# A change to a kernel

A Trainium2 kernel in raw Bass. Each change is traced through the code before it is run; then its result is given, and at the end why.

## The inputs

From the reference program:

~~~python
D_MODEL = 1024
BATCH = 1
SEQ = 512
DEPTH = 2
DEC_BATCH = 1
DEC_SEQ = 32
PAST_LEN = 1024
CHUNK = 64
N_EVEN = (DEPTH + 1) // 2
N_ODD = DEPTH // 2
EPS = 1e-6
A_CHUNK = 128
A_WIDTH = D_MODEL // 2
A_HEADS = 4
A_GROUP = A_WIDTH // A_HEADS
B_HEAD_DIM = 64
B_Q_HEADS = (D_MODEL // 2) // B_HEAD_DIM
B_KV_HEADS = 2
B_GROUPS = B_Q_HEADS // B_KV_HEADS
B_WINDOW = 128
B_WIN_CHUNKS = B_WINDOW // CHUNK
B_QW = B_Q_HEADS * B_HEAD_DIM
B_KW = B_KV_HEADS * B_HEAD_DIM
ROPE_DIMS = B_HEAD_DIM // 4
ROPE_THETA = 500000.0
AB_IN = 2 * A_WIDTH + B_QW + 2 * B_KW
AB_OUT = A_WIDTH + B_QW
C_WINDOWS = (2, 4, 8, 16)
C_GROUPS = len(C_WINDOWS)
C_GROUP = D_MODEL // C_GROUPS
C_HIST = max(C_WINDOWS) - 1
D_FF = -(-8 * D_MODEL // (3 * 256)) * 256
kernel_name = 'hybrid_streaming_encoder_step'
_drawn_inputs = setup_inputs
def setup_inputs(seed: int = 0) -> dict:
    key = jax.random.key(seed)
    ks = jax.random.split(key, 18)
    f32 = jnp.float32
    nrm = lambda k, shape, s: jax.random.normal(k, shape, f32) * s
    return {
        'x_prompt': nrm(ks[0], (BATCH, SEQ, D_MODEL), 1.0),
        'x_sample': nrm(ks[1], (DEC_BATCH, DEC_SEQ, D_MODEL), 1.0),
        'cache_b_k': nrm(ks[2], (N_EVEN, DEC_BATCH, B_WINDOW, B_KV_HEADS, B_HEAD_DIM), 1.0),
        'cache_b_v': nrm(ks[3], (N_EVEN, DEC_BATCH, B_WINDOW, B_KV_HEADS, B_HEAD_DIM), 1.0),
        'state_c_pool': nrm(ks[4], (N_ODD, DEC_BATCH, C_HIST, D_MODEL), 1.0),
        'norm_g': 1.0 + nrm(ks[5], (DEPTH, 4, D_MODEL), 0.05),
        'ab_w_in': nrm(ks[6], (N_EVEN, D_MODEL, AB_IN), D_MODEL ** -0.5),
        'a_ln_g': 1.0 + nrm(ks[7], (N_EVEN, A_WIDTH), 0.05),
        'a_ln_b': nrm(ks[8], (N_EVEN, A_WIDTH), 0.02),
        'a_ws': nrm(ks[9], (N_EVEN, A_HEADS, A_CHUNK, A_CHUNK), A_CHUNK ** -0.5),
        'a_bs': 1.0 + nrm(ks[10], (N_EVEN, A_HEADS, A_CHUNK), 0.05),
        'b_sinks': nrm(ks[11], (N_EVEN, B_Q_HEADS), 0.5),
        'ab_w_out': nrm(ks[12], (N_EVEN, AB_OUT, D_MODEL), AB_OUT ** -0.5),
        'c_w': nrm(ks[13], (N_ODD, C_GROUPS, C_GROUP, C_GROUP), C_GROUP ** -0.5),
        'c_scale': 1.0 + nrm(ks[14], (N_ODD, D_MODEL), 0.05),
        'ffn_w_in': nrm(ks[15], (DEPTH, D_MODEL, 2 * D_FF), D_MODEL ** -0.5),
        'ffn_w_out': nrm(ks[16], (DEPTH, D_FF, D_MODEL), D_FF ** -0.5),
    }
def setup_inputs(seed=0):
    import zlib
    import numpy as np
    out = dict(_drawn_inputs(seed))
    spreads = {}
    factors = {'a_ln_b': 2.956, 'b_sinks': 8.0}
    for name, (base, spread) in spreads.items():
        noise = np.random.default_rng([zlib.crc32(name.encode()), seed]).standard_normal(out[name].shape)
        drawn = base * np.exp(spread * noise) if base else spread * noise
        out[name] = __import__('jax').numpy.asarray(drawn.astype(out[name].dtype))
    for name, factor in factors.items():
        out[name] = (out[name] * factor).astype(out[name].dtype)
    return out
~~~

## The kernel

This version passes the check below. Parts that the changes do not touch are left out, as marked.

~~~python
from contextlib import ExitStack
import concourse.bass as bass
import numpy as np
from concourse import mybir
F32 = mybir.dt.float32
F32R = mybir.dt.float32r
ACT = mybir.ActivationFunctionType
ALU = mybir.AluOpType
AX = mybir.AxisListType
P = 128
D = 1024
KC = D // P
SEQ, DEC, PAST = 512, 32, 1024
TOK = SEQ + DEC
CUT = 2 * P
DFF = 2816
FC = DFF // P
CHUNK = 64
NCH = SEQ // CHUNK
HD = 64
AW = 512
AH = 4
NQ, NKV = 8, 2
ROPE, THETA = 16, 500000.0
WIN = 128
HIST = 15
POOLS = (2, 4, 8, 16)
EPS = 1e-6
MASKED = -1e30
SCALE = HD ** -0.5
TILES = [(t * P, P) for t in range(SEQ // P)] + [(SEQ, DEC)]
NT = len(TILES)
STEP = P - HIST
POOL_TILES = [(t * STEP, min(P, TOK - t * STEP)) for t in range(-(-SEQ // STEP))]
POOL_OUT = [(t0 + (HIST if t0 else 0), t0 + n) for t0, n in POOL_TILES]
TAIL, TAIL_SEQ = POOL_TILES[-1][1], SEQ - POOL_TILES[-1][0]
TAIL_OUT = TOK - POOL_OUT[-1][0]
POOL_AT = 512 - POOL_OUT[-1][0]
assert len(POOL_TILES) == NT and TAIL + HIST <= P
PIECES = ((0, 6), (6, 12), (12, 17), (17, 22))
MIXER_STORES = (5, 7)
U_STEPS = (3, 3, 2, 3, 3, 2, 3, 3, 2, 4, 4)
U_THROUGH = (2, 5, 8)
GATE_BANKS = (0, 2, 4, 0)
OUT_STEPS = [(d, None) for d in range(4)] + [(d, b) for b in range(2) for d in range(4, KC)]
OUT_BANKS = (2, 4, 0)
NORM_POST = (1, 4, 7, 10)
Z_BEFORE = (0, len(OUT_STEPS), len(OUT_STEPS) + KC + 1, len(OUT_STEPS) + 3 * KC + 1)
H_BEFORE = (0, 2 * KC, 4 * KC, 6 * KC)
X_FFN, X_POOL = (KC, 4 * KC), 3 * KC
POOL_BANKS = ((4, 5), (0, 1, 2, 3))
SUM_AT, SPREAD_AT = (0, 0), (3, 3)
FILL_ROPE, FILL_GATE, FILL_X, FILL_SUM, FILL_DIAG, FILL_BAND = 20, 5, ((9, 9), (20, 9)), 5, 4, 13
U_IN = 0
U_OUT = U_IN + 14
U_FI = (U_OUT + KC, U_OUT + KC + 2 * FC + 4 * KC + 2)
U_FO = (U_FI[0] + 2 * FC, U_FI[1] + 2 * FC)
U_C = U_FO[0] + 4 * KC
U_END = U_FO[1] + 4 * KC
NRAW, NSPLIT = 2, 4
assert U_C + 2 == U_FI[1]
UNIT = 8 * P
def unit_columns(m):
    for base in U_FO:
        if base <= m < base + 4 * KC:
            a, b = PIECES[(m - base) % 4]
            return (b - a) * P
    return UNIT
def unit_dmas(m):
    if U_IN + 6 <= m < U_IN + 10:
        return 2
    return 3 if U_OUT <= m < U_FI[0] else 1
def loaded(m):
    return 16 * sum(unit_dmas(j) for j in range(m % NRAW, m + 1, NRAW))
def shape_constants():
    pos = np.concatenate([np.arange(SEQ), PAST + np.arange(DEC)]).astype(np.float32)
    inv = np.float32(THETA) ** (-np.arange(ROPE // 2, dtype=np.float32) * np.float32(2.0) / np.float32(ROPE))
    ang = (pos[:, None] * inv.astype(np.float32)[None, :]).astype(np.float32)
    cos, sin = np.ones((P, TOK), np.float32), np.zeros((P, TOK), np.float32)
    for p in range(P):
        d = p % HD
        if d < ROPE:
            cos[p] = np.cos(ang[:, d % (ROPE // 2)])
            sin[p] = np.sin(ang[:, d % (ROPE // 2)]) * (-1.0 if d < ROPE // 2 else 1.0)
    return np.concatenate([np.eye(P, dtype=np.float32), cos, sin, pooling_matrices()], axis=1)
# ... lines 86 to 100 left out
def build(nc, x_prompt, x_sample, cache_k, cache_v, state, norm_g, ab_w_in, ln_g, ln_b, a_ws, a_bs, b_sinks,
          ab_w_out, c_w, c_scale, ffn_w_in, ffn_w_out, constants,
          y_p, y_s, bk_p, bv_p, cp_p, bk_s, bv_s, cp_s, av_s):
    with ExitStack() as ctx:
        def sb(name, shape, dt=F32, scope=ctx):
            return scope.enter_context(nc.sbuf_tensor(name, shape, dt))
        def sem(name):
            return ctx.enter_context(nc.semaphore(name))
        ps = ctx.enter_context(nc.psum_tensor("ps", [P, 8 * 512], F32))
        def flat(b, c0, n, p=P):
            return ps[0:p, b * 512 + c0:b * 512 + c0 + n]
        def pair(b):
            return flat(b, 512 - CUT, TOK)
        def part(bank, b):
            return flat(bank + 1, 0, TOK - CUT) if b else flat(bank, 512 - CUT, CUT)
        def width(b):
            return TOK - CUT if b else CUT
        def frames(b):
            return slice(CUT, TOK) if b else slice(0, CUT)
        h = sb("h", [P, KC, TOK])
        xhi = sb("xhi", [P, KC, TOK], F32R)
        with ExitStack() as used:
            xlo = sb("xlo", [P, KC, TOK], F32R, used)
# ... lines 124 to 128 left out
        r_pre = sb("r_pre", [P, TOK])
# ... lines 130 to 141 left out
        def gain(layer, j, k):
            c = (layer * 4 + j) * KC + k
            return gains[:, c:c + 1]
        def scale_c(k):
            return gains[:, 64 + k:65 + k]
# ... lines 147 to 150 left out
            u_raw = ab_sb("u_raw", [P, AH, TOK])
# ... lines 152 to 156 left out
            q_r = ab_sb("q_r", [P, 4 * TOK])
            k_r = ab_sb("k_r", [P, TOK])
# ... lines 159 to 161 left out
            k_s = ab_sb("k_s", [P, P])
# ... lines 163 to 200 left out
        w_hi, w_lo, w_used = sem("w_hi"), sem("w_lo"), sem("w_used")
# ... lines 202 to 214 left out
        half_scaled = sem("half_scaled")
        h_added, h_squared, pre_added = sem("h_added"), sem("h_squared"), sem("pre_added")
        x_hi, x_lo = sem("x_hi"), sem("x_lo")
        va_gelu, va_stats, va_bn, ln_rms_ready = sem("va_gelu"), sem("va_stats"), sem("va_bn"), sem("ln_rms_ready")
        ln_rstd_ready, va_normed, va_scaled, va_ready = sem("ln_rstd_ready"), sem("va_normed"), sem("va_scaled"), sem("va_ready")
        v_evacuated, rope_swapped, rope_sined, rope_cosined = sem("v_evacuated"), sem("rope_swapped"), sem("rope_sined"), sem("rope_cosined")
        rope_done, k_s_ready, k_turned, k_out_ready = sem("rope_done"), sem("k_s_ready"), sem("k_turned"), sem("k_out_ready")
        gate_done, gate_biased, sinks_ready = sem("gate_done"), sem("gate_biased"), sem("sinks_ready")
        scored, s_masked, topped, peaked = sem("scored"), sem("s_masked"), sem("topped"), sem("peaked")
        shifted, sink_shifted, exp_done, summed = sem("shifted"), sem("sink_shifted"), sem("exp_done"), sem("summed")
        den_ready, rden_ready, p_ready = sem("den_ready"), sem("rden_ready"), sem("p_ready")
        p_turned, p_t_ready, pv_done, att_hi, att_lo = sem("p_turned"), sem("p_t_ready"), sem("pv_done"), sem("att_hi"), sem("att_lo")
        u_evacuated, u_gelu, ya_ready, ya_hi, ya_lo = sem("u_evacuated"), sem("u_gelu"), sem("ya_ready"), sem("ya_hi"), sem("ya_lo")
        ya_last, v_copied, v_turned, v_ready, rope_scaled = sem("ya_last"), sem("v_copied"), sem("v_turned"), sem("v_ready"), sem("rope_scaled")
        gu_scaled, silu_done, m_ready, m_hi, m_lo = sem("gu_scaled"), sem("silu_done"), sem("m_ready"), sem("m_hi"), sem("m_lo")
        diag_ready, h_turned, h_tok_ready = sem("diag_ready"), sem("h_turned"), sem("h_tok_ready")
        band_dve, band_act, pooled, pool_out_ready = sem("band_dve"), sem("band_act"), sem("pooled"), sem("pool_out_ready")
        pool_done, out_half_done, ffn_half_done = sem("pool_done"), sem("out_half_done"), sem("ffn_half_done")
        z_squared = sem("z_squared")
        y_turned, y_ready_act, y_ready_dve = sem("y_turned"), sem("y_ready_act"), sem("y_ready_dve")
        y_stored, out_stored = sem("y_stored"), sem("out_stored")
        def spreads(n):
            return n + 1 if n < 6 else n
        def h_first_wait(engine, k):
            engine.wait_ge(h_first_odd if k % 2 else h_first_even, k // 2 + 1)
        block = ctx.enter_context(nc.Block())
        @block.sync
        def _(sp):
            rows = ab_w_in[0].rearrange("(k p) n -> p k n", p=P)
            out_rows = ab_w_out[0]
            def raw_free(m):
                if m >= NRAW:
                    sp.wait_ge(w_lo, m - NRAW + 1)
            def tiles(m, n=UNIT):
                return raw[:, m % NRAW, 0:n]
# ... lines 250 to 288 left out
            def load_ffn(layer):
# ... lines 290 to 300 left out
                with sp.Fori(0, KC // 2) as i:
                    for j in range(8):
# ... lines 303 to 306 left out
                        sp.dma_start(tiles(m, (b - a) * P).rearrange("p (c n) -> p c n", n=P),
                                     w_out[:, a:b, bass.ds(col, P)]).then_inc(w_loaded[m % NRAW], 16)
            load_ffn(0)
            for j in range(2):
# ... lines 311 to 333 left out
        def _(pe):
            def product(out, wh, wl, xh, xl, first, last):
                pe.matmul(out, wh, xh, start=first, stop=False)
                pe.matmul(out, wh, xl, start=False, stop=False)
                return pe.matmul(out, wl, xh, start=False, stop=last)
            def one_half(bank, b, m, tile, hi, lo, k, first, last):
                s = m % NSPLIT
                wh, wl = whi[:, s, tile * P:(tile + 1) * P], wlo[:, s, tile * P:(tile + 1) * P]
                return product(part(bank, b), wh, wl, hi[:, k, frames(b)], lo[:, k, frames(b)], first, last)
            def both_halves(bank, m, tile, hi, lo, k, first, last):
                for b in range(2):
                    mm = one_half(bank, b, m, tile, hi, lo, k, first, last)
                return mm
            def fill(n, bank, c0=384):
                for _ in range(n):
                    pe.matmul(flat(bank, c0, P), ident[:, :], ident[:, :], start=True, stop=True)
            def sum_squares_half(n, b):
                for t, c in enumerate((CUT, CUT + P, TOK - P) if b else (0, P)):
                    mm = pe.matmul(flat(6, 3 * b + t, 1), acc_post[:, c:c + P], ones[:, :], start=True, stop=True)
                mm.then_inc(sum_ready, 1)
            def spread_half(n, b):
                pe.wait_ge(rstd_ready, n + 1)
                for t, w in enumerate((P, P, TOK - CUT - 2 * P) if b else (P, P)):
                    lhs, rhs = rstd[:, 3 * b + t:3 * b + t + 1].broadcast_to([P, P]), ident[:, P - w:P]
                    mm = pe.matmul(flat(6, P + t * P, w), lhs, rhs, start=True, stop=True)
                mm.then_inc(rstd_spread, 1)
            def sum_squares(n, acc):
                for t in range(NT):
                    c, w = POOL_TILES[t] if n == 6 else (t * P if t < NT - 1 else TOK - P, P)
                    mm = pe.matmul(flat(6, t, 1, w), acc[:, c:c + w], ones[:, :], start=True, stop=True)
                mm.then_inc(sum_ready, 1)
            def spread(n):
                pe.wait_ge(rstd_ready, n + 1)
                for t, (t0, w) in enumerate(TILES):
                    if n == 0:
                        lhs, rhs = rstd[0:w, t:t + 1].broadcast_to([w, P]), ident[0:w, 0:w]
                    else:
                        lhs, rhs = rstd[:, t:t + 1].broadcast_to([P, P]), ident[:, P - w:P]
                    mm = pe.matmul(flat(6, P + t0, w), lhs, rhs, start=True, stop=True)
                mm.then_inc(rstd_spread, 1)
# ... lines 374 to 388 left out
            for j in range(4):
# ... lines 390 to 393 left out
                for t, (t0, n) in enumerate(TILES):
                    for c in range(2):
                        k = 2 * j + c
                        mm = product(flat(t, 0, AW, n), xhi[:, k, t0:t0 + n], xlo[:, k, t0:t0 + n],
                                     whi[:, s, c * AW:(c + 1) * AW], wlo[:, s, c * AW:(c + 1) * AW],
                                     k == 0, k == KC - 1)
                mm.then_inc(w_used, 1)
            h_first_wait(pe, 7)
            spread(0)
            m = U_IN + 4
            pe.wait_ge(w_lo, m + 1)
            for b in range(2):
                if b:
                    pe.wait_ge(va_gelu, 1)
                for k in range(KC):
                    mm = one_half((5, -1)[b], b, m, k, xhi, xlo, k, k == 0, k == KC - 1)
            mm.then_inc(w_used, 1)
            def gate(a):
                if a < 3:
                    pe.wait_ge(rope_cosined, a + 2)
                else:
                    pe.wait_ge(gate_biased, 1)
                for t, (t0, n) in enumerate(TILES):
                    mm = pe.matmul(flat(GATE_BANKS[a], t0, n), va[0:n, t, a * P:(a + 1) * P], wm_t[0:n, a, 0:n],
                                   start=True, stop=True)
                mm.then_inc(gate_done, 1)
            for r, bank in enumerate((6, 0, 2, 4, 6)):
# ... lines 421 to 439 left out
                if r == 3:
                    pe.wait_ge(rope_cosined, 1)
                    pe.wait_ge(rope_done, 1)
                    pe.transpose(flat(6, 0, P), k_r[:, SEQ - P:SEQ], ident[:, :])
                    pe.transpose(flat(6, P, P, DEC), k_r[:, SEQ:TOK], ident[:, :]).then_inc(k_turned, 1)
                    fill(FILL_ROPE, 7)
                    pe.wait_ge(wm_ready, 1)
                    pe.wait_ge(kc_ready, 1)
                if r == 4:
                    pe.wait_ge(rope_cosined, 1)
                    pe.wait_ge(k_out_ready, 1)
                for k in range(KC):
                    mm = both_halves(bank, m, k, xhi, xlo, k, k == 0, k == KC - 1)
                mm.then_inc(w_used, 1)
                if r == 3:
                    pe.wait_ge(va_ready, NT)
                    gate(0)
                    gate(1)
            gate(2)
            gate(3)
            def scores(c):
                bank = 2 + 2 * (c % 2)
                if c == 0:
                    pe.wait_ge(gate_biased, 2)
                    fill(FILL_GATE, bank)
                    pe.wait_ge(rope_done, 5)
                if c == 1:
                    pe.wait_ge(gate_biased, 3)
                if c >= 2:
                    pe.wait_ge(shifted, NKV * (c - 1))
                if c == NCH:
                    pe.wait_ge(k_s_ready, 1)
                    pe.wait_ge(kc_ready, 1)
                    for g in range(NKV):
                        r = slice(g * HD, (g + 1) * HD)
                        mm = pe.matmul(flat(bank + g, 0, P), q_r[r, 4 * SEQ:4 * TOK], k_s[r, :], start=True, stop=True)
                else:
                    for g in range(NKV):
                        r = slice(g * HD, (g + 1) * HD)
                        for j in range(2):
                            col = j * P
                            lhs = q_r[r, 4 * CHUNK * c + j * P:4 * CHUNK * c + (j + 1) * P]
                            if c % 2:
                                mm = pe.matmul(flat(bank + g, col, P), lhs, k_r[r, (c - 1) * CHUNK:(c + 1) * CHUNK],
                                               start=True, stop=True)
                                continue
                            mm = pe.matmul(flat(bank + g, col, CHUNK), lhs, k_r[r, c * CHUNK:(c + 1) * CHUNK],
                                           start=True, stop=True)
                            if c:
                                mm = pe.matmul(flat(bank + g, col + CHUNK, CHUNK), lhs, k_r[r, (c - 1) * CHUNK:c * CHUNK],
                                               start=True, stop=True)
                mm.then_inc(scored, 1)
            def turn_probs(c):
                if c == 0:
                    pe.wait_ge(rope_cosined, 5)
                else:
                    pe.wait_ge(p_t_ready, c)
                pe.wait_ge(p_ready, c + 1)
                w = CHUNK if c == 0 else P
                for j in range(2 if c == NCH else 4):
                    mm = pe.transpose(flat(6, j * P, P, w), s_sb[:, c % 2, j * P:j * P + w], ident[:, :])
                mm.then_inc(p_turned, 1)
            def weigh_values(c):
                pe.wait_ge(p_t_ready, c + 1)
                if c >= 1:
                    pe.wait_ge(att_lo, c)
                if c == 0:
                    pe.wait_ge(v_ready, 2)
                    pe.wait_ge(v_evacuated, 2)
                if c == NCH:
                    pe.wait_ge(vc_loaded, 16)
                    pe.wait_ge(set_gaps, 1)
                w = CHUNK if c == 0 else P
                for g in range(NKV):
                    cols = slice(g * HD, (g + 1) * HD)
                    v = v_s[:, cols] if c == NCH else v_t[:, c // 2, cols] if c % 2 else v_even[0:w, c // 2, cols]
                    n = P if c == NCH else 2 * P
                    mm = pe.matmul(ps[g * HD:(g + 1) * HD, 7 * 512:7 * 512 + n], v, p_t[0:w, g * n:(g + 1) * n],
                                   start=True, stop=True)
                mm.then_inc(pv_done, 1)
            def u_step(n):
                t, k = divmod(n, KC)
                m = U_IN + 10 + t
                if k == 0:
                    pe.wait_ge(w_lo, m + 1)
                    if t == 0:
                        pe.wait_ge(gate_biased, 4)
                    else:
                        pe.wait_ge(u_evacuated, t)
                mm = both_halves(0, m, k, xhi, xlo, k, k == 0, k == KC - 1)
                if k == KC - 1:
                    mm.then_inc(w_used, 1)
            for i in range(NCH + 3):
                if i <= NCH:
                    scores(i)
                if i == NCH + 2:
                    weigh_values(NCH)
                for n in range(sum(U_STEPS[:i]), sum(U_STEPS[:i + 1])):
                    u_step(n)
                if 1 <= i <= NCH + 1:
                    turn_probs(i - 1)
                if 2 <= i < NCH + 2:
                    weigh_values(i - 2)
            def out_rows(e, ks, first, last):
                d, b = OUT_STEPS[e]
                if b is None:
                    for k in ks:
                        mm = both_halves(OUT_BANKS[e % 3], U_OUT + d, k, yhi, ylo, k, k == first, k == last)
                else:
                    for k in ks:
                        mm = one_half(OUT_BANKS[e % 3], b, U_OUT + d, k, yhi, ylo, k, k == first, k == last)
                return mm
            for e, (d, b) in enumerate(OUT_STEPS):
                if e == 0:
                    for early in range(2):
                        pe.wait_ge(w_lo, U_OUT + early + 1)
                        if early == 0:
                            pe.wait_ge(att_lo, NCH + 1)
                        out_rows(early, range(4, KC), 4, None)
                    for k in range(4):
                        pe.wait_ge(ya_lo, k + 1)
                        mm = out_rows(0, range(k, k + 1), None, 3)
                elif e == 1:
                    mm = out_rows(1, range(4), None, 3)
                else:
# ... lines 565 to 567 left out
                    mm = out_rows(e, range(KC), 0, KC - 1)
                mm.then_inc(out_half_done if b == 0 else w_used, 1)
                if e == 8:
                    pe.wait_ge(acc_added, 8)
# ... lines 572 to 574 left out
            def ffn_layer(layer, n_post):
                base = U_FI[layer]
                for b in range(2):
                    fill(FILL_X[layer][b], 7)
                    for k in range(KC):
                        pe.wait_ge(x_lo, X_FFN[layer] + KC * b + k + 1)
                        for j in range(3):
# ... lines 582 to 584 left out
                            if b == 1 and k == KC - 1:
                                mm.then_inc(w_used, 1)
                        if b == 0 and k == SUM_AT[layer]:
                            if layer == 0:
# ... lines 589 to 599 left out
                for k in range(KC):
                    mm = both_halves(6, base + 3, k, xhi, xlo, k, k == 0, k == KC - 1)
                mm.then_inc(w_used, 1)
                with pe.Fori(1, FC // 2) as i:
                    for j in range(4):
# ... lines 605 to 607 left out
                        for k in range(KC):
                            mm = both_halves(2 * j, base + j, k, xhi, xlo, k, k == 0, k == KC - 1)
                        mm.then_inc(w_used, 1)
                pe.wait_ge(gu_scaled, FC * (layer + 1) - 1)
                base = U_FO[layer]
# ... lines 613 to 737 left out
        def _(act):
            def hi_part(m, i=0, step=0):
                if step:
                    act.wait_ge(w_loaded[m % NRAW], i * (16 * step // NRAW) + loaded(m))
                    act.wait_ge(w_used, i * step + (m - NSPLIT + 1))
                else:
                    act.wait_ge(w_loaded[m % NRAW], loaded(m))
                    if m >= NSPLIT:
                        act.wait_ge(w_used, m - NSPLIT + 1)
                n = unit_columns(m)
                act.activation(whi[:, m % NSPLIT, 0:n], raw[:, m % NRAW, 0:n], ACT.Copy).then_inc(w_hi, 1)
            def root_half(n, b):
                act.wait_ge(sum_ready, n)
                c = slice(3, 6) if b else slice(0, 2)
                act.activation(rms[:, c], flat(6, 3 * b, 3 if b else 2), ACT.Sqrt, scale=1.0 / D, bias=eps[:, :]).then_inc(rms_ready, 1)
            def keep_spread_half(n, b):
                act.wait_ge(rstd_spread, spreads(n))
                act.activation(r_post[:, frames(b)], flat(6, P, width(b)), ACT.Copy).then_inc(r_ready, 1)
# ... lines 756 to 769 left out
            def keep_spread(n, dst):
                act.wait_ge(rstd_spread, spreads(n))
                act.activation(dst[:, :], flat(6, P, TOK), ACT.Copy).then_inc(r_ready, 1)
            def warm(func):
                act.activation(warmed[:, :], eps[:, :], func)
# ... lines 775 to 790 left out
            for k in range(KC):
# ... lines 792 to 795 left out
                h_first_wait(act, k)
                act.activation(xhi[:, k, :], h[:, k, :], ACT.Copy, scale=gain(0, 0, k)).then_inc(x_hi, 1)
                if k in (0, 4):
                    hi_part(k // 4)
# ... lines 800 to 811 left out
            hi_part(6)
            act.wait_ge(w_used, 4)
            for t, (t0, n) in enumerate(TILES):
                act.activation(va[0:n, t, :], flat(t, 0, AW, n), ACT.Gelu_apprx_tanh, scale=rstd[0:n, t:t + 1])\
                    .then_inc(va_gelu, 1)
            keep_spread(0, r_pre)
            act.wait_ge(w_used, 5)
            for b, bank in enumerate((5, -1)):
                act.activation(gated[:, AH - 1, frames(b)], part(bank, b), ACT.Copy).then_inc(v_copied, 1)
            act.wait_ge(va_bn, NT)
            act.activation(ln_rms[:, :], mean_var[:, :, 1], ACT.Sqrt, bias=eps[:, :]).then_inc(ln_rms_ready, 1)
# ... lines 823 to 832 left out
            def exps(c):
                w = CHUNK if c == 0 else P
                n = 2 if c == NCH else 4
                s = s_sb[:, c % 2, 0:n * P].rearrange("p (c s) -> p c s", c=n)[:, :, 0:w]
                act.wait_ge(sink_shifted, c + 1)
                act.activation(den[:, c % 2, 0:n], sunk[:, c % 2, 0:n], ACT.Exp)
                act.activation(s, s, ACT.Exp).then_inc(exp_done, 1)
            def keep_turned(c):
                act.wait_ge(p_turned, c + 1)
                if c >= 1:
                    act.wait_ge(pv_done, c)
                w = CHUNK if c == 0 else P
                n = (2 if c == NCH else 4) * P
                act.activation(p_t[0:w, 0:n], flat(6, 0, n, w), ACT.Copy).then_inc(p_t_ready, 1)
            def attended(c):
                n = DEC if c == NCH else CHUNK
                return slice(c * CHUNK, c * CHUNK + n), flat(7, 0, 4 * n).rearrange("p (t q) -> p t q", t=4)
            def attended_hi(c):
                act.wait_ge(pv_done, c + 1)
                cols, src = attended(c)
                act.activation(yhi[:, 4:8, cols], src, ACT.Copy).then_inc(att_hi, 1)
            for i in range(NCH + 3):
                if i <= NCH:
                    exps(i)
                if 1 <= i <= NCH + 1:
                    keep_turned(i - 1)
                if i >= 2:
                    attended_hi(i - 2)
                if i in U_THROUGH:
                    hi_part(14 + U_THROUGH.index(i))
            for t in range(3):
                act.wait_ge(u_evacuated, t + 1)
                act.activation(u_raw[:, t, :], u_raw[:, t, :], ACT.Gelu_apprx_tanh).then_inc(u_gelu, 1)
            act.wait_ge(u_evacuated, 4)
            act.activation(u_raw[:, 3, :], u_raw[:, 3, :], ACT.Gelu_apprx_tanh).then_inc(u_gelu, 1)
            hi_part(17)
            for t in range(AH):
                if t < 3:
                    act.wait_ge(ya_ready, t + 1)
                else:
                    act.wait_ge(ya_last, 1)
                act.activation(yhi[:, t, :], gated[:, t, :], ACT.Copy).then_inc(ya_hi, 1)
            def evacuate_z(e, out, squares, src, scale=1.0):
                act.activation(out, src, ACT.Copy, scale=scale)
                if e >= 2:
                    act.wait_ge(acc_added, e - 1)
                act.activation(squares, src, ACT.Square, scale=scale).then_inc(z_evacuated, 1)
            def evacuate_out(e):
                d, b = OUT_STEPS[e]
                bank = OUT_BANKS[e % 3]
                if b == 0:
                    act.wait_ge(out_half_done, e - 3)
                else:
                    act.wait_ge(w_used, U_OUT + d + 1)
                if b is None:
                    evacuate_z(e, z[:, d, :], tmp2[:, e % 2, :], pair(bank))
                else:
                    evacuate_z(e, z[:, d, frames(b)], tmp2[:, e % 2, frames(b)], part(bank, b))
            def residual_half(s, b, split, between, follow=None):
                for k in range(KC):
                    n = H_BEFORE[s] + KC * b + k
                    act.wait_ge(h_added, n + 1)
                    if split:
                        act.activation(xhi[:, k, frames(b)], h[:, k, frames(b)], ACT.Copy, scale=split(k)).then_inc(x_hi, 1)
                    if k == 0:
                        act.activation(acc_pre[:, frames(b)], h[:, k, frames(b)], ACT.Square).then_inc(h_squared, 1)
                    else:
                        if k >= 3:
                            act.wait_ge(pre_added, n - 1)
                        act.activation(tmp2[:, k % 2, frames(b)], h[:, k, frames(b)], ACT.Square).then_inc(h_squared, 1)
                    if follow and k:
                        follow(b, k - 1)
# ... lines 905 to 909 left out
                def step(e):
                    evacuate_out(e)
                    hi_part(U_OUT + e)
# ... lines 913 to 926 left out
            def ffn_layer(layer, n_post):
# ... lines 928 to 932 left out
                def tiles_pair(i, following, i2, step2):
                    for f in range(2):
                        act.wait_ge(gu_scaled, i * 2 + (FC * layer + f + 1))
                        act.activation(tmp2[:, 0, :], tmp[:, 0, :], ACT.Silu).then_inc(silu_done, 1)
                        hi_part(following + 2 * f, i2, step2)
                        act.wait_ge(m_ready, i * 2 + (FC * layer + f + 1))
                        act.activation(mhi[:, bass.ds(i * 2 + f, 1), :].rearrange("p o n -> p (o n)"), tmp2[:, 1, :],
                                       ACT.Copy).then_inc(m_hi, 1)
                        hi_part(following + 2 * f + 1, i2, step2)
# ... lines 942 to 946 left out
                def evacuate_z_loop(s, d, i, bank, used):
                    act.wait_ge(w_used, i * 8 + used)
                    act.activation(z[:, bass.ds(i * 2 + d, 1), :].rearrange("p o n -> p (o n)"), pair(bank), ACT.Copy)
                    act.wait_ge(acc_added, i * 2 + (Z_BEFORE[s] + d - 1))
                    act.activation(tmp2[:, d, :], pair(bank), ACT.Square).then_inc(z_evacuated, 1)
# ... lines 952 to 960 left out
            def evacuate_last(s, b):
                if b == 0:
                    act.wait_ge(ffn_half_done, s // 2 + 1)
                else:
                    act.wait_ge(w_used, U_FO[s // 2] + 4 * KC)
                evacuate_z(Z_BEFORE[s] + KC - 1 + b, z[:, KC - 1, frames(b)], tmp2[:, 1, frames(b)], part(2, b))
            ffn_layer(0, 2)
            def keep_turned_h(b, k):
                act.wait_ge(h_turned, KC * b + k + 1)
                c = slice(k * P, (k + 1) * P)
                bank = 2 * (k % 3) + b
                if b:
                    act.activation(h_tok[0:TAIL, NT - 1, c], flat(bank, 2 * P, P, TAIL), ACT.Copy)
                act.activation(h_tok[:, 2 * b:2 * b + 2, c], flat(bank, 0, 2 * P).rearrange("p (t n) -> p t n", n=P),
                               ACT.Copy).then_inc(h_tok_ready, 1)
# ... lines 976 to 981 left out
            def last_and_diagonals():
                evacuate_last(1, 1)
                for k in range(KC):
                    op = act.activation(gain_diag[:, k, :], ident[:, :], ACT.Copy, scale=gain(1, 0, k))
                op.then_inc(diag_ready, 1)
# ... lines 987 to 995 left out
            def pool_evacuate(e, b):
                if b and e % 4 == 3:
                    act.wait_ge(w_used, U_C + e // 4 + 1)
                else:
                    act.wait_ge(pool_done, KC + e - e // 4 + 1 if b else e + 1)
                if b:
                    act.wait_ge(acc_added, Z_BEFORE[2] + KC + e - 1)
                    act.activation(tmp2[:, e % 2, frames(1)], flat(POOL_BANKS[1][e % 4], 0, width(1)), ACT.Square,
                                   scale=scale_c(e)).then_inc(z_squared, 1)
                    return
                evacuate_z(Z_BEFORE[2] + KC * b + e, z_pool[:, e, frames(b)], tmp2[:, e % 2, frames(b)],
                           flat(POOL_BANKS[b][e % len(POOL_BANKS[b])], 0, width(b)), scale_c(e))
# ... lines 1008 to 1037 left out
            def keep_y(t, upper):
                n = TILES[t][1]
                op = act.activation(y_tok[0:n, t, 512 * upper:512 * (upper + 1)], flat(2 * (t % 4) + upper, 0, 512, n), ACT.Copy)
                if upper:
                    op.then_inc(y_ready_act, 1)
# ... lines 1043 to 1057 left out
        def _(dve):
            def lo_part(m, i=0, step=0):
                dve.wait_ge(w_hi, i * step + (m + 1) if step else m + 1)
                s, n = m % NSPLIT, unit_columns(m)
                dve.tensor_tensor(wlo[:, s, 0:n], raw[:, m % NRAW, 0:n], whi[:, s, 0:n].bitcast(F32), ALU.subtract)\
                    .then_inc(w_lo, 1)
            def invert(n):
                dve.wait_ge(rms_ready, n + 1)
                if n == 6:
                    dve.reciprocal(rstd[0:TAIL, NT - 1:NT], rms[0:TAIL, NT - 1:NT])
                    dve.reciprocal(rstd[:, 0:NT - 1], rms[:, 0:NT - 1]).then_inc(rstd_ready, 1)
                    return
                dve.reciprocal(rstd[:, 0:NT], rms[:, 0:NT]).then_inc(rstd_ready, 1)
            def invert_half(n, b):
                dve.wait_ge(rms_ready, n + 1)
                if n == 7:
                    dve.wait_ge(pool_out_ready, 1)
                c = slice(3, 6) if b else slice(0, 2)
                dve.reciprocal(rstd[:, c], rms[:, c]).then_inc(rstd_ready, 1)
# ... lines 1077 to 1110 left out
            for t, (t0, n) in enumerate(TILES):
                dve.tensor_scalar(va[0:n, t, :], va[0:n, t, :], mean_var[0:n, t, 0:1], ln_rstd[0:n, t:t + 1],
                                  ALU.subtract, ALU.mult).then_inc(va_normed, 1)
            lo_part(7)
            half = ROPE // 2
            swap = [*range(half, ROPE), *range(half), *range(ROPE, 32)]
            def rope_parts(r):
                dve.wait_ge(w_used, U_IN + 6 + r)
                if r >= 2:
                    dve.wait_ge(rope_done, r - 1)
                elif r == 0:
                    dve.wait_ge(x_lo, KC)
                src = pair((6, 0, 2, 4, 6)[r])
                dve.stream_shuffle(tmp[:, r % 2, :], src, swap).then_inc(rope_swapped, 1)
                dve.tensor_tensor(tmp2[:, r % 2, :], src, cossin[:, 0, :], ALU.mult).then_inc(rope_cosined, 1)
                dve.wait_ge(rope_swapped, r + 1)
                dve.tensor_tensor(tmp[:, r % 2, :], tmp[:, r % 2, :], cossin[:, 1, :], ALU.mult).then_inc(rope_sined, 1)
            def rope_sum(r):
                dve.wait_ge(rope_sined, r + 1)
                dve.wait_ge(rope_cosined, r + 1)
                a, b = tmp[:, r % 2, :], tmp2[:, r % 2, :]
                if r == 0:
                    dve.tensor_tensor(k_r[:, :], a, b, ALU.add).then_inc(rope_done, 1)
                    return
                t = r - 1
# ... lines 1136 to 1142 left out
            for a in range(2):
                dve.tensor_tensor(cossin[:, a, :], cossin[:, a, :], r_pre[:, :], ALU.mult).then_inc(rope_scaled, 1)
            dve.wait_ge(v_turned, 1)
            dve.tensor_tensor(v_t[:, :, :], flat(5, 0, 512).rearrange("p (j n) -> p j n", j=4),
                              rstd[:, 0:4].unsqueeze(2).broadcast_to([P, 4, P]), ALU.mult).then_inc(v_evacuated, 1)
            dve.tensor_scalar(v_s[0:DEC, :], flat(4, 0, P, DEC), rstd[0:DEC, 4:5], None, ALU.mult).then_inc(v_evacuated, 1)
            dve.wait_ge(rope_scaled, 2)
            def rope_step(r):
                if r == 2:
                    dve.wait_ge(ws_turned, 1)
                    turned = flat(4, 0, 512).rearrange("p (h i) -> p h i", h=AH)
                    dve.tensor_copy(wm_t[0:CHUNK, :, :], turned[0:CHUNK])
                    dve.tensor_copy(wm_t[CHUNK:P, :, CHUNK:P], turned[CHUNK:P, :, CHUNK:P]).then_inc(wm_ready, 1)
                    dve.wait_ge(kc_turned, 1)
                    dve.tensor_copy(k_s[:, CHUNK:P], flat(5, 0, CHUNK)).then_inc(kc_ready, 1)
                rope_parts(r)
                lo_part(8 + r)
                rope_sum(r)
            def bias_gate(a):
                dve.wait_ge(gate_done, a + 1)
                bank = GATE_BANKS[a]
                dve.tensor_tensor(gated[:, a, 0:SEQ].rearrange("p (n i) -> p n i", i=P),
                                  flat(bank, 0, SEQ).rearrange("p (n i) -> p n i", i=P),
                                  bs_b[:, a:a + 1, :].broadcast_to([P, SEQ // P, P]), ALU.add)
                dve.tensor_tensor(gated[:, a, SEQ:TOK], flat(bank, SEQ, DEC), bs_b[:, a, 0:DEC], ALU.add)\
                    .then_inc(gate_biased, 1)
            for r in range(5):
                rope_step(r)
                if r == 3:
                    dve.wait_ge(bs_loaded, 16)
                    bias_gate(0)
                    bias_gate(1)
            bias_gate(2)
            bias_gate(3)
            lo_part(13)
            def shift(c):
                n, b = (2, c % 2) if c == NCH else (4, c % 2)
                w = CHUNK if c == 0 else P
                sink = sink_s[:, :] if c == NCH else sink_p[:, :]
                npg = n // NKV
                dst = s_sb[:, b, 0:n * P].rearrange("p (c s) -> p c s", c=n)[:, :, 0:w]
                srcs = [flat(2 + 2 * (c % 2) + g, 0, npg * P).rearrange("p (c s) -> p c s", c=npg)[:, :, 0:w]
                        for g in range(NKV)]
                scale = SCALE
                dve.wait_ge(scored, c + 1)
                if c >= 2:
                    dve.wait_ge(p_turned, c - 1)
                if c == NCH:
                    for g in range(NKV):
                        dve.scalar_tensor_tensor(dst[:, g, :], srcs[g][:, 0, :], SCALE, mask_s[:, :],
                                                 ALU.mult, ALU.add).then_inc(s_masked, 1)
                    dve.wait_ge(s_masked, NKV)
                    srcs, scale = [dst[:, g:g + 1, :] for g in range(NKV)], 1.0
                for g in range(NKV):
                    dve.tensor_reduce(top[:, b, g * npg:(g + 1) * npg], srcs[g], AX.X, ALU.max).then_inc(topped, 1)
                dve.wait_ge(topped, NKV * (c + 1))
                dve.scalar_tensor_tensor(peak[:, b, 0:n], top[:, b, 0:n], scale, sink, ALU.mult, ALU.max).then_inc(peaked, 1)
                dve.wait_ge(peaked, c + 1)
                for g in range(NKV):
                    part = slice(g * npg, (g + 1) * npg)
                    dve.scalar_tensor_tensor(dst[:, part, :], srcs[g], scale,
                                             peak[:, b, part].unsqueeze(2).broadcast_to([P, npg, w]),
                                             ALU.mult, ALU.subtract).then_inc(shifted, 1)
                dve.tensor_tensor(sunk[:, b, 0:n], sink, peak[:, b, 0:n], ALU.subtract).then_inc(sink_shifted, 1)
            def denominator(c):
                n, b = (2, c % 2) if c == NCH else (4, c % 2)
                w = CHUNK if c == 0 else P
                p = s_sb[:, b, 0:n * P].rearrange("p (c s) -> p c s", c=n)[:, :, 0:w]
                dve.wait_ge(exp_done, c + 1)
                dve.tensor_reduce(den2[:, b, 0:n], p, AX.X, ALU.add).then_inc(summed, 1)
                dve.wait_ge(summed, c + 1)
                dve.tensor_tensor(den2[:, b, 0:n], den2[:, b, 0:n], den[:, b, 0:n], ALU.add).then_inc(den_ready, 1)
                dve.wait_ge(den_ready, c + 1)
                dve.reciprocal(rden[:, b, 0:n], den2[:, b, 0:n]).then_inc(rden_ready, 1)
            def attended_lo(c):
                n = DEC if c == NCH else CHUNK
                cols, src = slice(c * CHUNK, c * CHUNK + n), flat(7, 0, 4 * n).rearrange("p (t q) -> p t q", t=4)
                dve.wait_ge(att_hi, c + 1)
                dve.tensor_tensor(ylo[:, 4:8, cols], src, yhi[:, 4:8, cols].bitcast(F32), ALU.subtract).then_inc(att_lo, 1)
            def evacuate_u(t):
                dve.wait_ge(w_used, U_IN + 11 + t)
                dve.tensor_tensor(u_raw[:, t, :], pair(0), r_pre[:, :], ALU.mult).then_inc(u_evacuated, 1)
            dve.wait_ge(sinks_ready, 1)
            dve.wait_ge(set_sample, 1)
            for i in range(NCH + 3):
                if i <= NCH:
                    shift(i)
                    denominator(i)
                if i in U_THROUGH:
                    evacuate_u(U_THROUGH.index(i))
                if i >= 2:
                    attended_lo(i - 2)
                if i in U_THROUGH:
                    lo_part(14 + U_THROUGH.index(i))
            evacuate_u(3)
            dve.wait_ge(u_gelu, AH)
            dve.tensor_tensor(gated[:, AH - 1, :], gated[:, AH - 1, :], u_raw[:, AH - 1, :], ALU.mult).then_inc(ya_last, 1)
            lo_part(17)
            for t in range(AH):
                dve.wait_ge(ya_hi, t + 1)
                dve.tensor_tensor(ylo[:, t, :], gated[:, t, :], yhi[:, t, :].bitcast(F32), ALU.subtract).then_inc(ya_lo, 1)
            def add_squares(s, n, slot, i=0, step=0, b=None):
                n += Z_BEFORE[s]
                if step:
                    dve.wait_ge(z_evacuated, i * step + (n + 1))
                    dve.wait_ge(acc_added, i * step + n)
                else:
                    dve.wait_ge(z_evacuated, n + 1)
                    if n:
                        dve.wait_ge(acc_added, n)
                c = slice(0, TOK) if b is None else frames(b)
                dve.tensor_tensor(acc_post[:, c], acc_post[:, c], tmp2[:, slot, c], ALU.add).then_inc(acc_added, 1)
            def residual_half(s, b, layer, source, between):
                c = frames(b)
                def scale(k):
                    if k >= 2:
                        dve.wait_ge(h_added, H_BEFORE[s] + KC * b + k - 1)
                    dve.tensor_tensor(tmp[:, k % 2, c], source[:, k, c], r_post[:, c], ALU.mult).then_inc(half_scaled, 1)
                def lo(k):
                    dve.wait_ge(x_hi, X_FFN[layer] + KC * b + k + 1)
                    dve.scalar_tensor_tensor(xlo[:, k, c], h[:, k, c], gain(layer, 2, k), xhi[:, k, c].bitcast(F32),
                                             ALU.mult, ALU.subtract).then_inc(x_lo, 1)
                def add_square(k):
                    n = H_BEFORE[s] + KC * b + k
                    dve.wait_ge(h_squared, n + 1)
                    if k == 0:
                        dve.sem_inc(pre_added, 1)
                        return
                    dve.wait_ge(pre_added, n)
                    dve.tensor_tensor(acc_pre[:, c], acc_pre[:, c], tmp2[:, k % 2, c], ALU.add).then_inc(pre_added, 1)
                def follow(k):
                    if s % 2 == 0:
                        lo(k)
                    if s < 3:
                        add_square(k)
                scale(0)
                for k in range(KC):
# ... lines 1280 to 1282 left out
                    dve.scalar_tensor_tensor(h[:, k, c], tmp[:, k % 2, c], gain(layer, 3 if s % 2 else 1, k), h[:, k, c],
                                             ALU.mult, ALU.add).then_inc(h_added, 1)
                    if k:
                        follow(k - 1)
# ... lines 1287 to 1290 left out
                def step(e):
                    add_squares(0, e, e % 2, b=1)
                    lo_part(U_OUT + e)
# ... lines 1294 to 1307 left out
            def ffn_layer(layer, n_post):
# ... lines 1309 to 1313 left out
                def tiles_pair(i, following, i2, step2):
                    for f in range(2):
                        at = (lambda v: i * 2 + (fb + f + v))
                        gate, up = pair(4 * f), pair(4 * f + 2)
                        r = r_pre[:, :]
                        dve.wait_ge(w_used, i * 4 + (base + 2 * f + 2))
                        dve.wait_ge(w_lo, i * 4 + (base + 4 + 2 * f))
                        dve.tensor_tensor(tmp[:, 0, :], gate, r, ALU.mult)
# ... lines 1322 to 1431 left out
            def zero_sum(n):
                pool.wait_ge(sum_ready, n)
                pool.memset(acc_post[:, :], 0.0).then_inc(acc_zeroed, 1)
# ... lines 1435 to 1450 left out
_INS = ["x_prompt", "x_sample", "cache_b_k", "cache_b_v", "state_c_pool", "norm_g", "ab_w_in", "a_ln_g", "a_ln_b",
        "a_ws", "a_bs", "b_sinks", "ab_w_out", "c_w", "c_scale", "ffn_w_in", "ffn_w_out"]
_OUTS = [(1, SEQ, D), (1, DEC, D), (1, 1, WIN, NKV, HD), (1, 1, WIN, NKV, HD), (1, 1, HIST, D),
         (1, 1, DEC, NKV, HD), (1, 1, DEC, NKV, HD), (1, 1, HIST, D), (1, 1, DEC, AH, P)]
def kernel(**inputs):
# ... lines 1456 to 1462 left out
    for name, a in named:
        arrays[f"in_{name}_dram"] = a
        args.append(nc.dram_tensor(f"in_{name}_dram", a.shape, _mybir.dt.from_np(a.dtype), kind="ExternalInput").ap())
    for i, shape in enumerate(_OUTS):
        args.append(nc.dram_tensor(f"out_{i}_dram", shape, _mybir.dt.float32, kind="ExternalOutput").ap())
# ... lines 1468 to 1471 left out
~~~

## The check

Each version is built for the chip and then run in the instruction-level simulator with its race detector on. The run must end, and the outputs must be finite and agree with the reference within bounds. A version can fail by a data race, a semaphore race, a deadlock, NaN or inf, wrong values, a read of memory that it has not written, or a refusal by the build. The simulator fills memory that was never written with NaN and refuses most reads of bytes that still belong to an earlier tile.

## Change 1, to the kernel above

~~~diff
--- before.py
+++ after.py
@@ -42,6 +42,7 @@
 U_STEPS = (3, 3, 2, 3, 3, 2, 3, 3, 2, 4, 4)
 U_THROUGH = (2, 5, 8)
 GATE_BANKS = (0, 2, 4, 0)
+U_BANKS = (4, 0, 4, 0)
 OUT_STEPS = [(d, None) for d in range(4)] + [(d, b) for b in range(2) for d in range(4, KC)]
 OUT_BANKS = (2, 4, 0)
 NORM_POST = (1, 4, 7, 10)
@@ -458,13 +459,11 @@
             gate(2)
             gate(3)
             def scores(c):
-                bank = 2 + 2 * (c % 2)
+                bank = 2 + c % 2
                 if c == 0:
                     pe.wait_ge(gate_biased, 2)
                     fill(FILL_GATE, bank)
                     pe.wait_ge(rope_done, 5)
-                if c == 1:
-                    pe.wait_ge(gate_biased, 3)
                 if c >= 2:
                     pe.wait_ge(shifted, NKV * (c - 1))
                 if c == NCH:
@@ -472,21 +471,21 @@
                     pe.wait_ge(kc_ready, 1)
                     for g in range(NKV):
                         r = slice(g * HD, (g + 1) * HD)
-                        mm = pe.matmul(flat(bank + g, 0, P), q_r[r, 4 * SEQ:4 * TOK], k_s[r, :], start=True, stop=True)
+                        mm = pe.matmul(flat(bank, 2 * g * P, P), q_r[r, 4 * SEQ:4 * TOK], k_s[r, :], start=True, stop=True)
                 else:
                     for g in range(NKV):
                         r = slice(g * HD, (g + 1) * HD)
                         for j in range(2):
-                            col = j * P
+                            col = (2 * g + j) * P
                             lhs = q_r[r, 4 * CHUNK * c + j * P:4 * CHUNK * c + (j + 1) * P]
                             if c % 2:
-                                mm = pe.matmul(flat(bank + g, col, P), lhs, k_r[r, (c - 1) * CHUNK:(c + 1) * CHUNK],
+                                mm = pe.matmul(flat(bank, col, P), lhs, k_r[r, (c - 1) * CHUNK:(c + 1) * CHUNK],
                                                start=True, stop=True)
                                 continue
-                            mm = pe.matmul(flat(bank + g, col, CHUNK), lhs, k_r[r, c * CHUNK:(c + 1) * CHUNK],
+                            mm = pe.matmul(flat(bank, col, CHUNK), lhs, k_r[r, c * CHUNK:(c + 1) * CHUNK],
                                            start=True, stop=True)
                             if c:
-                                mm = pe.matmul(flat(bank + g, col + CHUNK, CHUNK), lhs, k_r[r, (c - 1) * CHUNK:c * CHUNK],
+                                mm = pe.matmul(flat(bank, col + CHUNK, CHUNK), lhs, k_r[r, (c - 1) * CHUNK:c * CHUNK],
                                                start=True, stop=True)
                 mm.then_inc(scored, 1)
             def turn_probs(c):
@@ -522,20 +521,20 @@
                 m = U_IN + 10 + t
                 if k == 0:
                     pe.wait_ge(w_lo, m + 1)
-                    if t == 0:
-                        pe.wait_ge(gate_biased, 4)
+                    if t < 2:
+                        pe.wait_ge(gate_biased, 3 + t)
                     else:
-                        pe.wait_ge(u_evacuated, t)
-                mm = both_halves(0, m, k, xhi, xlo, k, k == 0, k == KC - 1)
+                        pe.wait_ge(u_evacuated, t - 1)
+                mm = both_halves(U_BANKS[t], m, k, xhi, xlo, k, k == 0, k == KC - 1)
                 if k == KC - 1:
                     mm.then_inc(w_used, 1)
             for i in range(NCH + 3):
                 if i <= NCH:
                     scores(i)
-                if i == NCH + 2:
-                    weigh_values(NCH)
                 for n in range(sum(U_STEPS[:i]), sum(U_STEPS[:i + 1])):
                     u_step(n)
+                    if n == AH * KC - 3:
+                        weigh_values(NCH)
                 if 1 <= i <= NCH + 1:
                     turn_probs(i - 1)
                 if 2 <= i < NCH + 2:
@@ -1181,7 +1180,7 @@
                 sink = sink_s[:, :] if c == NCH else sink_p[:, :]
                 npg = n // NKV
                 dst = s_sb[:, b, 0:n * P].rearrange("p (c s) -> p c s", c=n)[:, :, 0:w]
-                srcs = [flat(2 + 2 * (c % 2) + g, 0, npg * P).rearrange("p (c s) -> p c s", c=npg)[:, :, 0:w]
+                srcs = [flat(2 + c % 2, 2 * g * P, npg * P).rearrange("p (c s) -> p c s", c=npg)[:, :, 0:w]
                         for g in range(NKV)]
                 scale = SCALE
                 dve.wait_ge(scored, c + 1)
@@ -1221,7 +1220,7 @@
                 dve.tensor_tensor(ylo[:, 4:8, cols], src, yhi[:, 4:8, cols].bitcast(F32), ALU.subtract).then_inc(att_lo, 1)
             def evacuate_u(t):
                 dve.wait_ge(w_used, U_IN + 11 + t)
-                dve.tensor_tensor(u_raw[:, t, :], pair(0), r_pre[:, :], ALU.mult).then_inc(u_evacuated, 1)
+                dve.tensor_tensor(u_raw[:, t, :], pair(U_BANKS[t]), r_pre[:, :], ALU.mult).then_inc(u_evacuated, 1)
             dve.wait_ge(sinks_ready, 1)
             dve.wait_ge(set_sample, 1)
             for i in range(NCH + 3):
~~~

### Trace

1. The diff, hunk by hunk.
- Constants: adds `U_BANKS = (4, 0, 4, 0)`.
- `scores` head: `bank` becomes `2 + c % 2`; the wait `gate_biased >= 3` at c == 1 is removed.
- `scores` body: both groups g write one bank, at columns `(2 * g + j) * P` (sample chunk: `2 * g * P`), in place of `bank + g`.
- `u_step`: accumulates in `U_BANKS[t]`; waits become `gate_biased >= 3 + t` (t < 2) and `u_evacuated >= t - 1`.
- PE loop: `weigh_values(NCH)` moves to after `u_step(29)`.
- `shift`: `srcs` read bank `2 + c % 2` from column `2 * g * P`.
- `evacuate_u`: reads `pair(U_BANKS[t])`.

2. Score layout, writer against reader. c = 0: bank 2, 64 columns at 0, 128, 256, 384. c = 1: bank 3, 128 columns at 0, 128, 256, 384, ending at 512. c = 2: bank 2, col and col + 64, highest 384 + 64 + 64 = 512. c = 8: bank 2, columns 0 and 256, width 128. `shift` with npg = 2 reads 256 columns from 0 and from 256, cut to `0:w`; with c = 8, npg = 1, it reads 128 from 0 and 256. Every read column is written by the same c, all inside the bank. Each matmul has `start=True, stop=True`, so clearing written-bits costs no partial sum. `fill(FILL_GATE, bank)` at c = 0 still targets bank 2, columns 384 to 512, ahead of the scores.

3. The removed `gate_biased >= 3`. Are banks 2 and 3 free for scores(1)? gate(1) writes `GATE_BANKS[1]` = 2 over 544 columns, so bank 2 and 32 columns of bank 3; `bias_gate(1)` reads them and makes `gate_biased` 2. scores(0) waits `gate_biased >= 2`. Rope r = 2 uses `pair(2)`, banks 2 and 3; its readers are covered by `pe.wait_ge(rope_done, 5)`, whose increments in `rope_sum` are partly left out, in unchanged lines. scores(1) now writes bank 3 only, not banks 4 and 5, so the wait at c = 0 closes it.

4. Reuse of the score banks. scores(c) waits `shifted >= 2 * (c - 1)`: c = 2 needs 2, both groups of shift(0), the last readers of bank 2. c = 3 needs 4, shift(1), bank 3. c = 8 needs 14, shift(6), bank 2. `shift(c)` waits `scored >= c + 1`. While VectorE reads bank 2, TensorE writes bank 3 or others. No cross-engine overlap.

5. U accumulation banks. `part(4, 0)` is bank 4 columns 256 to 512, `part(4, 1)` bank 5 columns 0 to 288; `pair(4)` reads the same 544 columns. t = 0 (n = 0 to 7): earlier users of banks 4 and 5 are rope r = 3, gate(2) and `bias_gate(2)`; `gate_biased >= 3` follows the last of these. t = 1 (n = 8 to 15), banks 0 and 1: gate(3) and `bias_gate(3)`, closed by `gate_biased >= 4`. t = 2 (n = 16), bank 4: `u_evacuated >= 1`, from `evacuate_u(0)`. t = 3 (n = 24), bank 0: `u_evacuated >= 2`, from `evacuate_u(1)`. `evacuate_u(t)` waits `w_used >= 11 + t`; unit m = 10 + t raises it to m + 1. Banks 4, 5, 0, 1 take no other matmul in the loop: scores use 2 and 3, `turn_probs` 6, `weigh_values` 7.

6. Cycles. Prefix sums of `U_STEPS`: 0, 3, 6, 8, 11, 14, 16, 19, 22, 24, 28, 32. Unit t ends at i = 2, 5, 8, 10. n = 16 is at i = 6 and needs `evacuate_u(0)` at VectorE's i = 2, which needs n = 7 at i = 2. These waits are looser than before. At i = 10, n = 28 to 31, so `weigh_values(8)` fires once, after n = 29. It waits `p_t_ready >= 9` (keep_turned(8), after turn_probs(8) at i = 9 and `pv_done >= 8` from weigh_values(7) at i = 9) and `att_lo >= 8` (attended_lo(7), VectorE i = 9). None needs n = 30 or 31. `evacuate_u(3)` comes after attended_lo(8) and needs `w_used >= 14` from n = 31, reachable. No deadlock. Bank 7 matmuls in the middle of the bank 0 group clear only bank 7 bits.

7. Hand-over to `out_rows`. e = 0 writes banks 2 and 3, early = 1 writes banks 4 and 5, after `att_lo >= 9`. attended_lo(8) follows shift(8) and `evacuate_u(2)` in VectorE's queue, with self-waits between. The semaphore chain for bank 4: hi and lo of unit 15 come earlier, so the order rests on `att_lo >= 9`, issued two trips after `evacuate_u(2)`. Bank 2: shift(8), exps(8), turn_probs(8), weigh_values(8) form a semaphore chain. For bank 4 there is no printed wait on `u_evacuated >= 3` before the early write: `u_step` now stops at `u_evacuated >= 2`, ScalarE's `u_evacuated >= 3` wait comes after attended_hi(8). Only VectorE's in-order queue orders that read before the write; the read has long finished in practice, so this is at most a possible report, and later than step 8's place.

8. Two groups in one bank. `r = slice(g * HD, (g + 1) * HD)`: for g = 0 `q_r[r, ...]` and `k_r[r, ...]` start at partition 0, for g = 1 at partition 64, each 64 rows. The Trainium skill, "TensorE: Matmul & The Clock Gate", states that the row tile position follows the operands' start partition and that matmuls in different row groups run concurrently. So g = 0 is row tile 0 and g = 1 row tile 64. Outputs are `flat(bank, col, ...)` with p = 128: all four quadrants. Before the change g went to `bank + g`, separate banks. Now at c = 0: matmuls (g0, col 0), (g0, col 128), (g1, col 256), (g1, col 384), all into bank 2.

9. Does anything separate (g0, j1) from (g1, j0)? The loop holds no wait, and only the last matmul carries `then_inc(scored, 1)`. The Trainium skill, "PSUM — Partial Sum Buffer", states that different row tiles may not access one bank at once, that software must synchronise them, and that two such writes into one bank and quadrant raise the collision error; disjoint columns do not help. Program order of start and end does not prevent overlap. `weigh_values` differs: its groups share row tile 0 and write different partition halves. The conflict recurs for every c up to 8. Whether the builder or the race detector reports it, the Trainium skill does not say; in raw Bass it is a missing ordering between two accesses of one bank.

10. Weighing. Indices, bank reuse and waits close in steps 2 to 6. The unsynchronised row-tile writes into bank 2 at scores(0) are present on every schedule and come first; the bank 4 hand-over of step 7 is later, only possible, and of the same class. The numbers themselves would be right if matmuls ran serially, so a pass needs the checker to ignore row tiles. The forecast is a PSUM bank conflict, reported as a data race.

Verdict before the run: it fails with a data race (chance of passing: 22 in 100).

### Result

The version failed with a data race.

~~~text
PsumBankConflict: PSUM bank conflict (core 0): PE WRITE(ps) and the earlier PE WRITE(ps) both use PSUM bank 2, partitions 0-31, and nothing orders them: the earlier instruction is PE instruction #513 and engine PE is only synchronized with PE instructions through #496. PSUM collision: two Tensor Engine matmuls from different row tiles (stationary operands at SBUF partitions 0 and 64, tiling mode 64x128) write the same PSUM bank quadrant (partitions 0-127 and 0-127) without ordering. The PE array runs different row tiles of one tiling mode concurrently; on trn2 this is NRT error 1004 (PSUM_COLLISION) at 4 or more fp32 columns per matmul and silently wrong sums at 1-2 columns.
Prior Instruction I-937 :  PE Matmult out=[dt.float32@ps_set+1152:[[4096, 128], [1, 64]]] in=[dt.float32@k_r_set:[[544, 64], [1, 64]], dt.float32@q_r_set+128:[[2176, 64], [1, 128]]] start_tensor_calc=True stop_tensor_calc=True tile_size=(64, 128) tile_position=(0, 0) 
Current Instruction I-938 :  PE Matmult out=[dt.float32@ps_set+1280:[[4096, 128], [1, 64]]] in=[dt.float32@k_r_set+34816:[[544, 64], [1, 64]], dt.float32@q_r_set+139264:[[2176, 64], [1, 128]]] start_tensor_calc=True stop_tensor_calc=True tile_size=(64, 128) tile_position=(64, 0) 
~~~

## Trying a fix

Steps 8 and 9 found it: I-937 is the last g = 0 matmul of scores(1), at partition 0, and I-938 the first g = 1 matmul, at partition 64, both in bank 2 or 3 by `bank = 2 + c % 2`. Their completion must be ordered.

~~~diff
--- before.py
+++ after.py
@@ -223,4 +223,5 @@
         gate_done, gate_biased, sinks_ready = sem("gate_done"), sem("gate_biased"), sem("sinks_ready")
         scored, s_masked, topped, peaked = sem("scored"), sem("s_masked"), sem("topped"), sem("peaked")
+        group_scored = sem("group_scored")
         shifted, sink_shifted, exp_done, summed = sem("shifted"), sem("sink_shifted"), sem("exp_done"), sem("summed")
         den_ready, rden_ready, p_ready = sem("den_ready"), sem("rden_ready"), sem("p_ready")
@@ -472,8 +473,14 @@
                     for g in range(NKV):
                         r = slice(g * HD, (g + 1) * HD)
+                        if g:
+                            mm.then_inc(group_scored, 1)
+                            pe.wait_ge(group_scored, c + 1)
                         mm = pe.matmul(flat(bank, 2 * g * P, P), q_r[r, 4 * SEQ:4 * TOK], k_s[r, :], start=True, stop=True)
                 else:
                     for g in range(NKV):
                         r = slice(g * HD, (g + 1) * HD)
+                        if g:
+                            mm.then_inc(group_scored, 1)
+                            pe.wait_ge(group_scored, c + 1)
                         for j in range(2):
                             col = (2 * g + j) * P
~~~

Each chunk's last g = 0 matmul raises `group_scored` to c + 1 before any g = 1 matmul starts, so the row tiles no longer overlap. The awaited increment is already issued, hence no cycle. A return to a bank is ordered by `shifted`. The remaining risks are the extra semaphore and the bank 4 hand-over of step 7, which rests on in-order VectorE completion; `bias_gate`, with one increment after two reads, already relies on that. Chance of passing: 86 in 100.

The patched version passed the check.

The pass confirms that `group_scored` orders the two row tiles in each chunk's bank. The patch cures the fault and keeps one bank per chunk and the new U banks. It gives up the overlap of the g = 0 and g = 1 matmuls. Its sample-chunk hunk was not tested alone, and nothing was run on a chip. The cause's "of scores(1)" is false: elements 1152 and 1280 at 64 columns are scores(0), bank 2.

## Why change 1 failed

The deciding rule is in the message and in the Trainium skill, "PSUM — Partial Sum Buffer": different row tiles must not write one bank and quadrant at the same time, and software has to order them. Before the change the same back-to-back matmuls were protected by `flat(bank + g, ...)`, which gave each group its own bank. A chip would be harmed: at 64 columns, both sources give error 1004 (not run).

The trace in hindsight. Steps 8 and 9 decided it. The result settles step 9's doubt: the detector checks row tiles.

Step 7 is right that hi and lo of unit 15 come earlier: `lo_part(15)` runs at i = 5, before `evacuate_u(2)` at i = 8, and `lo_part(16)` follows it. Its "with self-waits between" holds only for shift(8): waits on VectorE's own work stand in `denominator(8)`, ahead of `evacuate_u(2)`, and none is printed between `evacuate_u(2)` and attended_lo(8). The patched version keeps this bank 4 hand-over unchanged and passed, so the possible report of step 7 did not come: the check accepts the in-order VectorE queue behind `att_lo >= 9`.

Step 3 rested on left-out lines of `rope_sum`.

To carry over. When a change packs several matmul outputs into one PSUM bank, check the start partition of each matmul's operands: matmuls from different row tiles of one tiling mode that write the same bank and quadrant need separate banks, or a wait or an explicit drain between them, even at disjoint columns and with `start=True, stop=True`.
